# A change to a kernel

A Trainium2 kernel in raw Bass. Each change is traced through the code before it is run; then its result is given, and at the end why.

## The inputs

From the reference program:

~~~python
D_MODEL = 2048
BATCH = 1
SEQ = 512
DEPTH = 1
MLA_V_DIM = 128
MLA_HEADS = (D_MODEL // 2) // MLA_V_DIM
MLA_NOPE_DIM = 128
MLA_ROPE_DIM = 64
MLA_QK_DIM = MLA_NOPE_DIM + MLA_ROPE_DIM
Q_LORA_RANK = 512
KV_LORA_RANK = 512
ROPE_THETA = 10000.0
SWA_HEAD_DIM = 64
SWA_HEADS = (D_MODEL // 2) // SWA_HEAD_DIM
SWA_KV_HEADS = 2
SWA_GROUP = SWA_HEADS // SWA_KV_HEADS
WINDOW = 128
NUM_BUCKETS = 32
MAX_DISTANCE = 128
Q_BLOCK = 128
MIX_WIDTH = MLA_HEADS * MLA_V_DIM + SWA_HEADS * SWA_HEAD_DIM
D_FF = ((-(-8 * D_MODEL // 3)) + 255) // 256 * 256
IN_SIZES = (Q_LORA_RANK, KV_LORA_RANK, MLA_ROPE_DIM,
            SWA_HEADS * SWA_HEAD_DIM, SWA_KV_HEADS * SWA_HEAD_DIM, SWA_KV_HEADS * SWA_HEAD_DIM)
IN_WIDTH = sum(IN_SIZES)
RMS_EPS = 1e-6
NEG_INF = -1e30
kernel_name = "hymba_mla_swa_sink_t5_sandwich"
_drawn_inputs = setup_inputs
def setup_inputs(seed: int = 0) -> dict:
    key = jax.random.key(seed)
    ks = jax.random.split(key, 20)
    f32 = jnp.float32
    def w(k, shape, fan_in):
        return jax.random.normal(k, shape, f32) * fan_in ** -0.5
    def gain(k, shape):
        return 1.0 + 0.05 * jax.random.normal(k, shape, f32)
    x = jax.random.normal(ks[0], (BATCH, SEQ, D_MODEL), f32)
    positions = jnp.broadcast_to(jnp.arange(SEQ, dtype=jnp.int32)[None, :], (BATCH, SEQ))
    return {
        "x": x,
        "positions": positions,
        "g_mix_pre": gain(ks[1], (DEPTH, D_MODEL)),
        "w_in": w(ks[2], (DEPTH, D_MODEL, IN_WIDTH), D_MODEL),
        "g_cq": gain(ks[3], (DEPTH, Q_LORA_RANK)),
        "g_ckv": gain(ks[4], (DEPTH, KV_LORA_RANK)),
        "w_uq": w(ks[5], (DEPTH, Q_LORA_RANK, MLA_HEADS * MLA_QK_DIM), Q_LORA_RANK),
        "w_ukv": w(ks[6], (DEPTH, KV_LORA_RANK, MLA_HEADS * (MLA_NOPE_DIM + MLA_V_DIM)), KV_LORA_RANK),
        "sinks": 0.5 * jax.random.normal(ks[7], (DEPTH, SWA_HEADS), f32),
        "rel_bias": 0.5 * jax.random.normal(ks[8], (NUM_BUCKETS, SWA_HEADS), f32),
        "w_o": w(ks[9], (DEPTH, MIX_WIDTH, D_MODEL), MIX_WIDTH),
        "g_mix_post": gain(ks[10], (DEPTH, D_MODEL)),
        "g_ffn_pre": gain(ks[11], (DEPTH, D_MODEL)),
        "w_gate": w(ks[12], (DEPTH, D_MODEL, D_FF), D_MODEL),
        "w_up": w(ks[13], (DEPTH, D_MODEL, D_FF), D_MODEL),
        "w_down": w(ks[14], (DEPTH, D_FF, D_MODEL), D_FF),
        "g_ffn_post": gain(ks[15], (DEPTH, D_MODEL)),
    }
def setup_inputs(seed=0):
    import zlib
    import numpy as np
    out = dict(_drawn_inputs(seed))
    spreads = {}
    factors = {'sinks': 8.0}
    for name, (base, spread) in spreads.items():
        noise = np.random.default_rng([zlib.crc32(name.encode()), seed]).standard_normal(out[name].shape)
        drawn = base * np.exp(spread * noise) if base else spread * noise
        out[name] = __import__('jax').numpy.asarray(drawn.astype(out[name].dtype))
    for name, factor in factors.items():
        out[name] = (out[name] * factor).astype(out[name].dtype)
    return out
~~~

## The kernel

This version passes the check below. Parts that the changes do not touch are left out, as marked.

~~~python
import math
from contextlib import ExitStack
import numpy as np
import concourse.bass as bass
from concourse import mybir
F32 = mybir.dt.float32
F32R = mybir.dt.float32r
I32 = mybir.dt.int32
ALU = mybir.AluOpType
ACT = mybir.ActivationFunctionType
AX = mybir.AxisListType
P = 128
# ... lines 13 to 20 left out
NOPE = 128
# ... lines 22 to 30 left out
MLA_SCALE = 1.0 / math.sqrt(NOPE + ROPE)
# ... lines 32 to 35 left out
IN_PANELS = ([("ckv", j, C_KV + P * j) for j in range(KL)] + [("cq", j, C_Q + P * j) for j in range(KL)]
# ... lines 37 to 40 left out
Q_MLA = N_IN
# ... lines 42 to 45 left out
FF_PAIRS = FF_TILES // 2
ROUNDS = FF_PAIRS // 2
# ... lines 48 to 58 left out
    for _ in range(4):
# ... lines 60 to 66 left out
    half = NUM_BUCKETS // 2
# ... lines 68 to 76 left out
    half = ROPE // 2
    f = np.float32(ROPE_THETA) ** (-np.arange(half, dtype=np.float32) / np.float32(half))
    return np.tile(f.astype(np.float32), P // half)[:, None]
def build(nc, x, positions, g_mix_pre, w_in, g_cq, g_ckv, w_uq, w_ukv, sinks, rel_bias, w_o,
          g_mix_post, g_ffn_pre, w_gate, w_up, w_down, g_ffn_post, buckets, inv_freq, out):
    ctx = ExitStack()
    with ctx:
# ... lines 84 to 86 left out
        def sem(name):
            return ctx.enter_context(nc.semaphore(name))
# ... lines 89 to 167 left out
        w_slot = [[sb("w0a", 198, [P, 4, 512]), sb("w0b", 206, [P, 4, 512])],
# ... lines 169 to 173 left out
        xf_hi = [sb(f"xf_hi{i}", kb, [P, 8, 256], F32R) for i, kb in enumerate((118, 126, 134, 142, 158, 70, 54))]
# ... lines 175 to 244 left out
        x_tr = sem("x_tr")
        x_scaled = sem("x_scaled")
        x_sum = sem("x_sum")
        x_rstd = sem("x_rstd")
# ... lines 249 to 254 stand in the diff
        p1_copied = sem("p1_copied")
        c_added = sem("c_added")
        c_silu = sem("c_silu")
        c_gated = sem("c_gated")
# ... lines 259 to 326 left out
        wg_v = w_gate[0].rearrange("(k two p) n -> p two k n", p=P, two=2)
        wu_v = w_up[0].rearrange("(k two p) n -> p two k n", p=P, two=2)
# ... lines 329 to 333 left out
        def split_parts(q, slot):
# ... lines 335 to 340 left out
            for c0, w, a in ((0, NOPE, 0), (NOPE, ROPE, 2 * NOPE)):
                hi, lo = (k4(t, 384)[:, :, a:a + 2 * w].rearrange("p k (h n) -> p k h n", h=2)
# ... lines 343 to 361 left out
        def split_hi(q, slot):
# ... lines 363 to 368 left out
            for dst, src, _ in split_parts(q, slot):
                last = nc.scalar.activation(dst, src, ACT.Copy)
            last.then_inc(hi_ready, 1)
        def split_lo(q, slot):
            nc.vector.wait_ge(hi_ready, q + 1)
            for hi, src, dst in split_parts(q, slot):
                last = nc.vector.tensor_tensor(dst, src, f(hi), ALU.subtract)
# ... lines 376 to 378 left out
        MAXI, NEGM, SINKN, SINKE, TOTAL, RECI = range(6)
        def unit(u):
            return u // 4, u // 8, u % 4, (P if u % 4 == 0 else 0)
        def halves(u):
            first = 2 * u - (u + 3) // 4
            return [(kb, first + m) for m, kb in enumerate((1,) if u % 4 == 0 else (0, 1))]
# ... lines 385 to 406 left out
            group = 2 * half + cb // 2
            return 4 * group + 2 * (cb % 2) + t + 1
        def a11_raw(j):
# ... lines 410 to 418 stand in the diff
        FIRST_PAIR = [sum(CHUNKS[:c]) for c in range(len(CHUNKS) + 1)]
        ITERS = 2 * len(CHUNKS)
        PLAIN = 7 * (ITERS - 1)
        FORMS = PLAIN + 4
        PLAIN_BLOCKS = ((0, 0, 0), (1, 0, 1), (2, 1, 0), (3, 1, 1))
# ... lines 424 to 455 left out
        def hf(c, f_, j, h, t):
            if f_ < 6:
                part = hfs[f_][0][:, j, h, :]
            elif c == 0:
# ... lines 460 to 468 left out
        def xf(f_, h, kk, t):
            return (xf_hi, xf_lo)[h][f_][:, kk, P * t:P * t + P]
        def order(b):
            return (0, 5, 1, 2, 3, 4, 6) if b == 0 else (0, 1, 2, 3, 4, 5, 6)
        def unit_no(b, f_, v):
            return 28 * b + 4 * order(b).index(f_) + v_order(b, f_).index(v)
        def v_order(b, f_):
            return (2, 3, 0, 1) if (b, f_) == (0, 0) else (0, 1, 2, 3)
        def unit_place(u):
# ... lines 478 to 485 stand in the diff
            return (0, 1, 5, 2, 3, 4, 6) if b == 0 else (0, 1, 2, 3, 4, 5, 6)
        def c_count(b, k):
            return 7 * b + c_order(b).index(k) + 1
        def slots(b):
            return ((0, 2, 1), (1, 0, 2), (2, 1, 0))[b % 3]
# ... lines 491 to 497 stand in the diff
            slot, count = LOADS[b, what]
            return slot_in[slot][half], 32 * count
        def unit_source(b, f_, v):
            s1, s2, s3 = slots(b)
            if (b, f_) == (0, 1) and v >= 2:
                return w_early[:, 2 * v - 4:2 * v - 2, :]
            slot = (s1, s2, s2, s1, s3, s1 if b else s3, s2)[f_]
            return w_slot[slot][v // 2][:, 2 * (v % 2):2 * (v % 2) + 2, :]
        H_FORM = (3, 1, 2, 6, 5, 0, 4)
        def h_place(b, i):
            m = h_form(b, i)
            if b == ROUNDS - 1 and i > 0:
# ... lines 510 to 518 left out
        def three(out_ap, a, b, first, last):
            nc.tensor.matmul(out_ap, a[0], b[0], start=first, stop=False)
# ... lines 521 to 524 left out
        def _(sp_):
# ... lines 526 to 550 left out
            def load(b, what, half):
                slot, _ = LOADS[b, what]
                two, right = {"b11": (0, 0), "b12": (0, 1), "b22": (1, 1), "b21": (1, 0), "b21 first": (1, 0)}[what]
                n0 = 256 * b + right * (DFF // 2)
                for w_v, c0 in ((wg_v, 0), (wu_v, 256)):
                    sp_.dma_start(w_place(b, what, half)[:, :, c0:c0 + 256],
                                  w_v[:, two, 4 * half:4 * half + 4, n0:n0 + 256]).then_inc(slot_in[slot][half], 16)
# ... lines 558 to 587 left out
            def forms_stored(pairs):
# ... lines 589 to 592 left out
                if rounds == ROUNDS:
                    sp_.wait_ge(h_last_out[0], 16 * 4)
                    sp_.wait_ge(h_last_out[1], 16 * 2)
            def fetch_h(c, f_):
# ... lines 597 to 601 left out
                elif f_ < 6:
# ... lines 603 to 608 left out
            def store_form(b, i):
# ... lines 610 to 615 left out
                place, stored = h_place(b, i)
                sp_.dma_start(dst, f(place[:, :, :, :]).rearrange("p j h n -> p j (h n)")).then_inc(stored, 16)
            sp_.wait_ge(used, Q_FFN)
            load(0, "b21 first", 0)
            load(0, "b21 first", 1)
            load(0, "b12", 0)
# ... lines 622 to 624 left out
            for half in range(2):
                sp_.wait_ge(u_lo, unit_no(0, 5, 2 * half + 1) + 1)
                load(0, "b22", half)
            for b in range(ROUNDS):
                for f_ in order(b):
                    for v in range(4):
                        if v % 2 and f_ in (3, 4, 5, 6):
# ... lines 632 to 643 stand in the diff
                        if b > EXTRA and (f_, v) == (3, 0):
                            store_form(b - 1, -1)
                        if b and (f_, v) in STORE_AT:
                            store_form(b - 1, STORE_AT[f_, v])
                        if b == ROUNDS - 1 and (f_, v) == (5, 1):
# ... lines 649 to 651 left out
                        if b == ROUNDS - 1 and (f_, v) == (6, 0):
# ... lines 653 to 658 left out
            sp_.wait_ge(u_done, 28 * ROUNDS)
# ... lines 660 to 662 left out
            for n in range(PLAIN + 3):
                it, f_ = divmod(n, 7)
                if it + 1 < ITERS:
                    c, cb = (it + 1) // 2, (it + 1) % 2
                    if f_ in (1, 3, 4) or (f_ == 5 and n != 12):
# ... lines 668 to 670 left out
                        elif f_ == 3:
                            fetch_w(c, cb, 0, 0, w_b11, b11_in)
                        elif f_ == 4:
# ... lines 674 to 676 left out
                if n == 5:
                    store_form(ROUNDS - 1, -1)
                if 6 <= n < 13:
                    store_form(ROUNDS - 1, n - 6)
# ... lines 681 to 706 left out
        def _(pool):
# ... lines 708 to 727 left out
            for latent in range(2):
                for j in range(1, KL):
# ... lines 730 to 732 left out
                    nc.gpsimd.tensor_tensor(sq_sum[:, :], sq_sum[:, :], sqt[:, :], ALU.add).then_inc(sq_added, 1)
            pool.wait_ge(sumsq_c, 2)
            make(nc.gpsimd.memset(f(vpad[1][:]), 0.0))
            for u in range(UNITS):
# ... lines 737 to 739 left out
                nc.gpsimd.tensor_tensor(blk, blk, stat(u, RECI).unsqueeze(2).broadcast_to([P, 4, 256 - lo]),
                                        ALU.mult).then_inc(s_norm, 1)
            pool.wait_ge(s_out, UNITS)
            pool.wait_ge(used, N_IN)
            nc.gpsimd.memset(tri[:, :], 0.0).then_inc(made_m, 1)
            pool.wait_ge(made_m, 1)
            nc.gpsimd.affine_select(out=tri[:, 384:512], in_=tri[:, 384:512], compare_op=ALU.is_ge, fill=NEG,
# ... lines 747 to 752 stand in the diff
                if scale is None:
                    nc.scalar.activation(dst, src, ACT.Copy).then_inc(act_h, 1)
                else:
                    nc.scalar.activation(dst, src, ACT.Copy, scale=scale).then_inc(act_h, 1)
# ... lines 757 to 764 left out
            def root_of(t0, t1, n):
                act.wait_ge(mean_done, n)
                nc.scalar.activation(root[:, t0:t1], mean[:, t0:t1], ACT.Sqrt).then_inc(root_done, 1)
# ... lines 768 to 778 left out
            nc.scalar.activation(ss4[:, 0, 0:1], ones[:, 0:1], ACT.Copy)
            act.wait_ge(gain_cols, 1)
            for c in range(KD):
                if c in (2, 6):
# ... lines 783 to 785 left out
                    nc.scalar.activation(whi[0][:, ks], raw[0][:, ks],
                                         ACT.Copy).then_inc((first_hi, hi_ready)[half], 1)
# ... lines 788 to 803 left out
            def split_queries_hi(gh, half):
                nc.scalar.activation(qs[gh % 2][0][:, half, :], sq[:, 2 * gh + half, :],
                                     ACT.Copy).then_inc(q_hi, 1)
# ... lines 807 to 811 left out
            def window(s):
                def value_out():
                    if s >= 4:
                        u = s - 4
                        gh, _, n, _ = unit(u)
                        act.wait_ge(s_pv, u + 1)
                        nc.scalar.activation(mix_s[:, 2 * gh:2 * gh + 2, P * n:P * n + P],
                                             bank[7][:, 0:256].rearrange("p (c n) -> p c n", c=2),
                                             ACT.Copy).then_inc(s_out, 1)
                if 3 <= s < UNITS + 3:
# ... lines 822 to 824 left out
                    for kb, h in halves(u):
                        act.wait_ge(s_t, h + 1)
                        nc.scalar.activation(spt[u % 2][0][:, kb, :], half_bank(h), ACT.Copy).then_inc(s_hi, 1)
                if s < UNITS:
                    gh, _, n, lo = unit(s)
# ... lines 830 to 845 left out
            for q in range(N_IN):
                what, j, _ = IN_PANELS[q]
# ... lines 848 to 864 left out
                if q == 2:
                    act.wait_ge(angle_done, 1)
                    nc.scalar.activation(sin_t[:, :], ang[:, :], ACT.Sin).then_inc(sines, 1)
                    nc.scalar.activation(kk[:, :], ang[:, :], ACT.Sin, scale=0.5).then_inc(sines, 1)
# ... lines 869 to 902 left out
            def exponentials(h):
                act.wait_ge(m_neg, h + 1)
                for i in range(TB):
                    blk = mp[h % 2][:, i, 0:P * (i + 1)]
                    nc.scalar.activation(blk, blk, ACT.Exp, bias=stat(h, NEGM)[:, i:i + 1],
                                         scale=MLA_SCALE, accum_out=stat(h, TOTAL)[:, i:i + 1]
                                         ).then_inc(m_exp, 1)
            def transposed_hi(h):
                if h >= 2:
                    act.wait_ge(m_pv, h - 1)
                for i, (o, w) in enumerate(PT_PARTS):
                    act.wait_ge(m_t, 3 * h + i + 1)
                    nc.scalar.activation(mpt[h % 2][0][:, o:o + w], bank[4 + i][:, 0:w],
                                         ACT.Copy).then_inc(m_hi, 1)
            def head_out(h):
                act.wait_ge(m_pv, h + 1)
                nc.scalar.activation(mix_m[:, h, :], value_bank(h), ACT.Copy).then_inc(m_out, 1)
# ... lines 920 to 980 left out
            def x_copies(half, j):
                for kk in range(4 * j, 4 * j + 4):
# ... lines 983 to 986 left out
                    for e in range(2):
                        place = ((a11_raw(j), x_raw(4, j)), (x_raw(1, j), x_raw(6, j)))[half][e]
                        nc.scalar.activation(place[:, kk % 4, :], bank[4 + kk % 4][:, 256 * e:256 * e + 256], ACT.Copy,
                                             scale=gffn[:, 2 * kk + e:2 * kk + e + 1]).then_inc(x_scaled, 1)
            def x_form_hi(f_, j=0):
                if f_ in (0, 5):
                    act.wait_ge(x_scaled, 16)
                    raw_form = (x_a11 if f_ == 0 else x_a12)[:, :, :]
                    nc.scalar.activation(xf_hi[f_][:, :, :], raw_form, ACT.Copy).then_inc(x_hi, 1)
# ... lines 996 to 1004 stand in the diff
                nc.scalar.activation(early_hi[u][:, :, :], unit_source(0, 0, 2 + u), ACT.Copy).then_inc(u_hi, 1)
            for i in range(O_PANELS):
                half, g, j, cb, kg = o_panel(i)
# ... lines 1008 to 1022 left out
            def split_unit_hi(b, f_, v):
                u = unit_no(b, f_, v)
                if u >= 5:
                    act.wait_ge(u_done, u - 2)
                elif u == 2:
                    act.wait_ge(used, Q_FFN)
                else:
                    act.wait_ge(lo_ready, Q_FFN)
# ... lines 1031 to 1037 stand in the diff
            def copy_p1(b):
                act.wait_ge(u_done, 28 * b + 4)
                if b:
                    act.wait_ge(h_tr, 4 * b - 1)
                else:
                    act.wait_ge(x1_out, 16 * TB)
                nc.scalar.activation(c_p1[:, :, :], product_bank(b, 0)[:, :, :], ACT.Copy).then_inc(p1_copied, 1)
            def silu(b, i):
                c, rows, _ = h_block(i)
                act.wait_ge(c_added, max(c_count(b, k) for k in (3, 4, 5, 6)[:i + 1]))
                act.wait_ge(x_rstd, 1)
                nc.scalar.activation(c[:, 0, 0:256], c[:, 0, 0:256], ACT.Silu, scale=rstd[:, 2 * rows:2 * rows + 1])
                nc.scalar.activation(c[:, 1, 0:256], c[:, 1, 0:256], ACT.Silu,
                                     scale=rstd[:, 2 * rows + 1:2 * rows + 2]).then_inc(c_silu, 1)
            def take_ht(b, i):
# ... lines 1053 to 1057 left out
                nc.scalar.activation(ht[:, h_block(i)[2], :, :],
                                     pair_[(7 * b + 3 + i) % 4][:, 0, :].rearrange("p (j n) -> p j n", j=2),
                                     ACT.Copy).then_inc(ht_taken, 1)
            def form_of_h_hi(b, i):
# ... lines 1062 to 1065 left out
                place, stored = h_place(b, i)
                if (b < ROUNDS - 1 or i <= 0) and m >= 2:
                    act.wait_ge(stored, 16 * (m // 2))
                nc.scalar.activation(place[:, :, 0, :], h_source(i), ACT.Copy).then_inc(h_hi, 1)
# ... lines 1070 to 1118 left out
            for b in range(1, ROUNDS):
# ... lines 1120 to 1145 left out
                            form_of_h_hi(b - 1, H_HI_AT[f_, v])
            def form_hi(n):
                it, f_, c, cb, np_ = product(n)
                if n < 2:
# ... lines 1150 to 1156 stand in the diff
                    act.wait_ge(d_done, n - 3)
                if n == 15:
                    act.wait_ge(h_last_out[0], 16 * 4)
                if n == 16:
                    act.wait_ge(h_last_out[1], 16 * 2)
                    act.wait_ge(h_lo, forms_before(ROUNDS))
                if f_ in SUM_OF:
                    act.wait_ge(d_sum, 4 * it + SUM_OF[f_] + 1)
                elif f_ == 0:
                    act.wait_ge(b11_in, 16 * (it + 1))
                elif f_ == 4:
# ... lines 1168 to 1170 left out
                nc.scalar.activation(ring(ring_hi, n), weights_form(f_, np_), ACT.Copy).then_inc(d_hi, 1)
            def product_copy(n):
                _, f_, _, cb, _ = product(n)
                act.wait_ge(d_done, n + 1)
                nc.scalar.activation(y_of(f_, cb), pair_[product_pair(n)][:, :, :], ACT.Copy).then_inc(d_copied, 1)
            def plain_hi(n):
                act.wait_ge(d_done, n - 3)
                act.wait_ge((b11_in, b21_in, b12_in, b22_in)[n - PLAIN], 16 * ITERS)
                nc.scalar.activation(ring(ring_hi, n), plain_form(n)[:, :, :], ACT.Copy).then_inc(d_hi, 1)
# ... lines 1180 to 1184 left out
            for n in range(PLAIN):
# ... lines 1186 to 1189 left out
                if n == 0:
                    take_ht(ROUNDS - 1, 1)
                    silu(ROUNDS - 1, 2)
                if n == 1:
                    take_ht(ROUNDS - 1, 2)
                if n == 2:
                    silu(ROUNDS - 1, 3)
# ... lines 1197 to 1232 left out
        def _(dve):
# ... lines 1234 to 1238 left out
            def sub_lo(dst, src, hi):
                lows[0] += 1
                dve.wait_ge(act_h, lows[0])
                nc.vector.tensor_tensor(dst, src, f(hi), ALU.subtract).then_inc(act_l, 1)
            def scaled_lo(dst, src, g, hi):
                lows[0] += 1
                dve.wait_ge(act_h, lows[0])
                nc.vector.scalar_tensor_tensor(out=dst, in0=src, scalar=g, in1=f(hi), op0=ALU.mult,
                                               op1=ALU.subtract).then_inc(act_l, 1)
# ... lines 1248 to 1256 left out
            def norm_column(col, count):
                dve.wait_ge(sumsq_x, TB * count)
                nc.vector.tensor_scalar(mean, ssum, 1.0 / D, EPS, ALU.mult, ALU.add).then_inc(mean_done, 1)
# ... lines 1260 to 1268 left out
            for c in range(KD):
                if c in (2, 6):
# ... lines 1271 to 1273 left out
                    nc.vector.tensor_tensor(wlo[0][:, ks], raw[0][:, ks], f(whi[0][:, ks]),
                                            ALU.subtract).then_inc((first_lo, lo_ready)[half], 1)
# ... lines 1276 to 1283 left out
            nc.vector.tensor_scalar(brow[:, :], bank[6][0:16, 0:BIAS_W], 1.0 / SWA_SCALE, None,
                                    ALU.mult).then_inc(brow_ready, 1)
# ... lines 1286 to 1322 left out
            def window(s):
# ... lines 1324 to 1329 left out
                if s < UNITS:
                    gh, _, n, lo = unit(s)
# ... lines 1332 to 1350 left out
                if s >= 3:
                    u = s - 3
                    for kb, h in halves(u):
                        dve.wait_ge(s_hi, h + 1)
                        nc.vector.tensor_tensor(spt[u % 2][1][:, kb, :], half_bank(h),
                                                f(spt[u % 2][0][:, kb, :]), ALU.subtract).then_inc(s_lo, 1)
                if 4 < s < 12 and s % 4 in (1, 2):
                    split_queries_lo(s // 4 + 1, s % 4 - 1)
            for q in range(N_IN):
                what, j, _ = IN_PANELS[q]
# ... lines 1361 to 1410 left out
            def rotate(src, n):
# ... lines 1412 to 1414 left out
                nc.vector.tensor_tensor(t_a[:, :], t_a[:, :], t_b[:, :], ALU.add).then_inc(r_done, 1)
# ... lines 1416 to 1418 left out
            def maxima(h):
# ... lines 1420 to 1423 left out
                for i in range(TB):
                    w = P * (i + 1)
                    dve.wait_ge(m_qk, 4 * h + i + 1)
                    nc.vector.tensor_tensor_reduce(
                        mp[h % 2][:, i, 0:w], bank[i][:, 0:w], tri[:, 384 - P * i:512], 1.0, -3e38,
                        ALU.add, ALU.max, stat(h, MAXI)[:, i:i + 1]).then_inc(m_max, 1)
                dve.wait_ge(m_max, 4 * h + 4)
                nc.vector.tensor_scalar(stat(h, NEGM), stat(h, MAXI), -MLA_SCALE, None,
                                        ALU.mult).then_inc(m_neg, 1)
            def probabilities(h):
                dve.wait_ge(m_exp, 4 * h + 4)
                link(nc.vector.reciprocal(stat(h, RECI), stat(h, TOTAL)))
                for i in range(TB):
                    blk = mp[h % 2][:, i, 0:P * (i + 1)]
                    nc.vector.tensor_scalar(blk, blk, stat(h, RECI)[:, i:i + 1], None,
                                            ALU.mult).then_inc(m_norm, 1)
            def transposed_lo(h):
                for i, (o, w) in enumerate(PT_PARTS):
                    dve.wait_ge(m_hi, 3 * h + i + 1)
                    nc.vector.tensor_tensor(mpt[h % 2][1][:, o:o + w], bank[4 + i][:, 0:w],
                                            f(mpt[h % 2][0][:, o:o + w]), ALU.subtract).then_inc(m_lo, 1)
# ... lines 1445 to 1487 left out
            def group_rstd(t0, t1, n_squares, n_root, n_rstd, meanwhile):
                c = slice(t0, t1)
                dve.wait_ge(o_sq, n_squares)
                link(nc.vector.tensor_reduce(ssum[:, c], ss4[:, c, :], AX.X, ALU.add))
                nc.vector.tensor_scalar(mean[:, c], ssum[:, c], 1.0 / D, EPS, ALU.mult,
                                        ALU.add).then_inc(mean_done, 1)
# ... lines 1494 to 1498 left out
            def mix_take(half, cb, t):
                dve.wait_ge(o_sq, mix_squared(half, cb, t))
                nc.vector.tensor_tensor(mixn[:, t, 512 * cb:512 * cb + 512], o_block(half, cb, t),
                                        gpost[:, 512 * cb:512 * cb + 512], ALU.mult).then_inc(o_taken, 1)
            def residual(t):
                half = t // 2
                dve.wait_ge(x_again, 32 * half + 32)
                dve.wait_ge(o_taken, 8 if t < 2 else 13 + t)
                nc.vector.scalar_tensor_tensor(out=x1[half][:, t % 2, :], in0=mixn[:, t % 2, :],
# ... lines 1508 to 1515 stand in the diff
                    last = nc.vector.tensor_tensor(s3, a11, a21, ALU.subtract)
# ... lines 1517 to 1528 stand in the diff
                if f_ in (0, 5):
                    raw_form = (x_a11 if f_ == 0 else x_a12)[:, :, :]
                    dst, hi = xf_lo[f_][:, :, :], f(xf_hi[f_][:, :, :])
                else:
# ... lines 1533 to 1540 stand in the diff
                hi, lo = unit_place(u)
                nc.vector.tensor_tensor(lo[:, :, :], unit_source(b, f_, v), f(hi[:, :, :]),
                                        ALU.subtract).then_inc(u_lo, 1)
            def weight_sum(b, form, half):
                s1, s2, s3 = (w_slot[slot][half][:, :, :] for slot in slots(b))
                t1 = w_early[:, :, :] if (b, half) == (0, 1) else s2
                if form == 1:
                    dve.wait_ge(*loaded(b, "b11", half))
                    dve.wait_ge(*loaded(b, "b12", half))
                    nc.vector.tensor_tensor(t1, t1, s1, ALU.subtract).then_inc(g_sum, 1)
                elif form == 2:
                    dve.wait_ge(*loaded(b, "b22", half))
                    dve.wait_ge(u_lo, unit_no(b, 1, 2 * half + 1) + 1)
# ... lines 1554 to 1567 stand in the diff
            for i in range(2, O_PANELS - 2):
                half, g, j, cb, kg = o_panel(i)
                split_lo(Q_OUT + i + 2, (Q_OUT + i) % 2)
                if i == 6:
# ... lines 1572 to 1583 left out
                if i == 29:
                    weight_sum(0, 1, 1)
            def c_sum(b, k):
                p1, u, v, w = (t[:, :, :] for t in (c_p1, c_u, c_v, c_w))
                dst, a, f_ = ((u, p1, 2), (v, u, 1), (w, u, 3), (u, v, 3), (v, v, 4), (p1, p1, 5), (w, w, 6))[k]
                dve.wait_ge(u_done, unit_no(b, max(f_, 2) if b or f_ != 5 else 2, 3) + 1)
                if k == 0:
                    dve.wait_ge(p1_copied, b + 1)
                else:
# ... lines 1593 to 1599 stand in the diff
                for t in range(2):
                    last = nc.vector.scalar_tensor_tensor(
                        out=c[:, t, 0:256], in0=c[:, t, 256:512], scalar=rstd[:, 2 * rows + t:2 * rows + t + 1],
                        in1=c[:, t, 0:256], op0=ALU.mult, op1=ALU.mult)
                last.then_inc(c_gated, 1)
            def form_of_h_sum(b, k):
                a11, a12, a21, a22 = (ht[:, m, :, :] for m in range(4))
                s3, s2 = h_s34[:, :, :], h_s2[:, :, :]
# ... lines 1608 to 1616 left out
                dst, a, c, op = ((s3, a11, a21, ALU.subtract), (a21, a21, a22, ALU.add), (s2, a22, s3, ALU.subtract),
                                 (s3, a12, s2, ALU.subtract))[k]
                nc.vector.tensor_tensor(dst, a, c, op).then_inc(h_sum, 1)
            def form_of_h_lo(b, i):
                m = h_form(b, i)
                dve.wait_ge(h_hi, m + 1)
                place, _ = h_place(b, i)
                nc.vector.tensor_tensor(place[:, :, 1, :], h_source(i), f(place[:, :, 0, :]),
                                        ALU.subtract).then_inc(h_lo, 1)
# ... lines 1626 to 1640 left out
            x_sum_of(S3_0)
            x_sum_of(S1_0)
            first_units(1, 2, 3)
            x_form_lo(1, 0)
            weight_sum(0, 1, 0)
            first_units(1, 3, 4)
            x_sum_of(S2_0)
            x_sum_of(S3_1)
            x_sum_of(S1_1)
            first_units(2, 0, 1)
# ... lines 1651 to 1671 stand in the diff
            x_form_lo(4, 0)
            dve.wait_ge(sumsq_x, 3 * TB)
            link(nc.vector.tensor_reduce(ssum, ss4[:, :, 0:2], AX.X, ALU.add))
            nc.vector.tensor_scalar(mean, ssum, 1.0 / D, EPS, ALU.mult, ALU.add).then_inc(mean_done, 1)
# ... lines 1676 to 1684 left out
            inverse_root(mean, root, y0, yy, cc_, rstd).then_inc(x_rstd, 1)
            dve.wait_ge(x_rstd, 1)
            first_units(5, 1, 2)
            x_form_lo(6, 1)
# ... lines 1689 to 1697 stand in the diff
            c_sum(0, 4)
            first_units(6, 3, 4)
            for b in range(1, ROUNDS):
                for f_ in range(7):
                    for v in range(4):
                        at = (f_, v)
                        split_unit_lo(b, f_, v)
                        if at in ((0, 0), (0, 2)):
                            weight_sum(b, 1, v // 2)
# ... lines 1707 to 1712 left out
                        if at in ((1, 1), (1, 3)):
                            weight_sum(b, 2, v // 2)
                        if at == (1, 2):
                            gate(b - 1, 3)
                        if at in ((2, 0), (2, 2)):
                            weight_sum(b, 3, v // 2)
# ... lines 1719 to 1731 left out
                        if at in ((5, 1), (5, 3)):
                            weight_sum(b, 6, v // 2)
# ... lines 1734 to 1745 left out
            def form_sum(n):
                it, f_, c, cb, np_ = product(n)
                b11, b12, b22, b21, t2 = (w[:, 0:np_, :] for w in (w_b11, w_b12, w_b22, w_b21, w_t2))
                sums = 4 * it + SUM_OF[f_]
                if f_ == 1:
                    dve.wait_ge(b11_in, 16 * (it + 1))
                    dve.wait_ge(b12_in, 16 * (it + 1))
                    nc.vector.tensor_tensor(b12, b12, b11, ALU.subtract).then_inc(d_sum, 1)
                elif f_ == 2:
# ... lines 1755 to 1758 left out
                    nc.vector.tensor_tensor(t2, b22, b12, ALU.subtract).then_inc(d_sum, 1)
                elif f_ == 3:
                    dve.wait_ge(d_sum, sums)
                    dve.wait_ge(d_lo, 7 * it + 1)
                    nc.vector.tensor_tensor(b11, t2, b11, ALU.subtract).then_inc(d_sum, 1)
                else:
# ... lines 1765 to 1767 left out
                    nc.vector.tensor_tensor(t2, b21, t2, ALU.subtract).then_inc(d_sum, 1)
            def form_lo(n):
                it, f_, c, cb, np_ = product(n)
                dve.wait_ge(d_hi, n + 1)
                nc.vector.tensor_tensor(ring(ring_lo, n), weights_form(f_, np_), f(ring(ring_hi, n)),
                                        ALU.subtract).then_inc(d_lo, 1)
            def plain_lo(n):
                dve.wait_ge(d_hi, n + 1)
                nc.vector.tensor_tensor(ring(ring_lo, n), plain_form(n)[:, :, :], f(ring(ring_hi, n)),
                                        ALU.subtract).then_inc(d_lo, 1)
            def product_add(n):
# ... lines 1779 to 1781 left out
                nc.vector.tensor_tensor(a, a, pair_[product_pair(n)][:, :, :], ALU.add).then_inc(d_added, 1)
            def combine(cb, k):
# ... lines 1784 to 1790 left out
                nc.vector.tensor_tensor(y_of(a, cb), y_of(a, cb), y_of(b, cb), ALU.add).then_inc(y_mixed, 1)
            def block_add(q):
# ... lines 1793 to 1795 left out
                nc.vector.tensor_tensor(a, a, pair_[product_pair(PLAIN + q)][:, :, :], ALU.add).then_inc(d_added, 1)
            def row_add(t, half):
                dve.wait_ge(d_done, PLAIN + 2 + 2 * (t - 2) + half + 1)
                a = y_part(t, half)[:, 512:1024]
                nc.vector.tensor_tensor(a, a, pair_[product_pair(PLAIN + 2 + half)][:, t - 2, :],
                                        ALU.add).then_inc(d_added, 1)
            def y_times_gain(t, half, cb):
# ... lines 1803 to 1805 left out
                nc.vector.tensor_tensor(a, a, g, ALU.mult).then_inc(gained, 1)
# ... lines 1807 to 1887 left out
        def _(pe):
# ... lines 1889 to 1891 left out
            def transposed_and_multiplied(src, before, wait_src, w_panel, operand):
                hi, lo = k16(whi[w_panel % 2]), k16(wlo[w_panel % 2])
# ... lines 1894 to 1933 left out
            def window(s):
# ... lines 1935 to 1965 left out
                if s >= 4:
# ... lines 1967 to 1971 left out
                    for m, (kb, e, h) in enumerate(parts):
                        pe.wait_ge(s_lo, h + 1)
                        c0 = 64 - 64 * e
# ... lines 1975 to 1979 left out
            for q in range(1, N_IN):
# ... lines 1981 to 1985 left out
                hi, lo = k16(whi[q % 2]), k16(wlo[q % 2])
# ... lines 1987 to 2008 left out
            def rotary_queries(p):
# ... lines 2010 to 2013 left out
                hi, lo = k4(whi[q % 2], 384), k4(wlo[q % 2], 384)
# ... lines 2015 to 2018 left out
            def queries(p, hh):
# ... lines 2020 to 2022 left out
                hi, lo = k4(whi[q % 2], 384), k4(wlo[q % 2], 384)
                for k in range(KL):
                    c0 = NOPE * hh
# ... lines 2026 to 2028 left out
            def keys_of(p, hh):
                hi, lo = k4(whi[(Q_MLA + 1) % 2]), k4(wlo[(Q_MLA + 1) % 2])
                for k in range(KL):
                    c0 = 256 * hh
# ... lines 2033 to 2035 left out
            def values_of(p, t, b):
                hi, lo = k4(whi[(Q_MLA + 1) % 2]), k4(wlo[(Q_MLA + 1) % 2])
# ... lines 2038 to 2087 left out
            def out_product(i, k, t):
                half, g, j, cb, kg = o_panel(i)
                q = Q_OUT + i
                hi, lo = k4(whi[q % 2]), k4(wlo[q % 2])
# ... lines 2092 to 2244 left out
            def plain_part(n, t, inner):
                c = len(CHUNKS) - 1
                _, rows, right = PLAIN_BLOCKS[n - PLAIN]
                form = PLAIN + 2 * right + inner
                dst = bank[2 * product_pair(n) + t]
                for k in range(CHUNKS[c]):
# ... lines 2251 to 2255 left out
                    first, end = (inner, k) == (0, 0), (inner, k) == (1, CHUNKS[c] - 1)
# ... lines 2257 to 2290 left out
~~~

## The check

Each version is built for the chip and then run in the instruction-level simulator with its race detector on. The run must end, and the outputs must be finite and agree with the reference within bounds. A version can fail by a data race, a semaphore race, a deadlock, NaN or inf, wrong values, a read of memory that it has not written, or a refusal by the build. The simulator fills memory that was never written with NaN and refuses most reads of bytes that still belong to an earlier tile. The race detector takes semaphore waits and drains, with what follows from them, as order. Queue order serves between TensorE's matmuls and transposes, except in the row-tile case below; on another engine it does not order a compute instruction's write after an earlier compute instruction's read, whatever the distance. It also counts as data races, when nothing orders them, two engines on one PSUM bank and 32-partition quadrant, reads included; two matmuls from different row tiles of one tiling mode into one bank and quadrant; and two Pool instructions in which different Q7 cores both read or both write the same 16 partitions, the cores being counted from each operand's start partition. A wait on an engine's compute instruction covers its earlier compute instructions. Most reads of SBUF or PSUM bytes last written under another tensor's name are refused, padding included.

## Change 1, to the kernel above

~~~diff
--- before.py
+++ after.py
@@ -249,6 +249,9 @@
         x_hi = sem("x_hi")
         x_lo = sem("x_lo")
         g_sum = sem("g_sum")
+        s4_in = [sem(f"s4_in{i}") for i in range(2)]
+        t3_in = [sem(f"t3_in{i}") for i in range(2)]
+        t4_in = [sem(f"t4_in{i}") for i in range(2)]
         u_hi = sem("u_hi")
         u_lo = sem("u_lo")
         u_done = sem("u_done")
@@ -410,9 +413,8 @@
             return x_a11[:, 4 * j:4 * j + 4, :]
         def x_raw(f_, j):
             return {1: x_a21, 2: x_s2, 3: x_s3, 4: x_a12, 6: x_a22}[f_][:, 4 * j:4 * j + 4, :]
-        S3_0, S1_0, S2_0, S3_1, S1_1, S4_0, S2_1, S4_1 = range(1, 9)
-        SUMS_DONE = {(1, 0): S1_0, (1, 1): S1_1, (2, 0): S2_0, (2, 1): S2_1, (3, 0): S3_0, (3, 1): S3_1,
-                     (4, 0): S4_0, (4, 1): S4_1}
+        S3_0, S1_0, S2_0, S3_1, S1_1, S2_1 = range(1, 7)
+        SUMS_DONE = {(1, 0): S1_0, (1, 1): S1_1, (2, 0): S2_0, (2, 1): S2_1, (3, 0): S3_0, (3, 1): S3_1}
         def x_count(f_, j):
             return {0: 1, 5: 2}[f_] if f_ in (0, 5) else 3 + 2 * (1, 2, 3, 4, 6).index(f_) + j
         CHUNKS = (2, 4, 4, 4, 4, 4)
@@ -478,8 +480,10 @@
             if u < 2:
                 return early_hi[u], early_lo[u]
             return unit_hi[u % 3], unit_lo[u % 3]
+        def sums_before(b):
+            return 8 * b - 4 if b else 0
         def t1_count(b, half):
-            return (2, 1)[half] if b == 0 else 8 * b + half + 1
+            return (2, 1)[half] if b == 0 else sums_before(b) + half + 1
         def product_bank(b, f_):
             return pair_[(7 * b + order(b).index(f_)) % 4]
         def c_order(b):
@@ -491,7 +495,7 @@
         LOADS = {}
         for b_ in range(ROUNDS):
             s1_, s2_, s3_ = slots(b_)
-            for what_, slot_ in ((("b11", s1_), ("b21 first", s3_), ("b12", s2_), ("b22", s3_), ("b21", s1_)) if b_ == 0
+            for what_, slot_ in ((("b11", s1_), ("b21 first", s3_), ("b12", s2_), ("b22", s3_)) if b_ == 0
                                  else (("b11", s1_), ("b12", s2_), ("b22", s3_), ("b21", s1_))):
                 LOADS[b_, what_] = slot_, sum(LOADS[key][0] == slot_ for key in LOADS) + 1
         def loaded(b, what, half):
@@ -632,12 +636,14 @@
                             if b or f_ != 5:
                                 sp_.wait_ge(u_lo, unit_no(b, f_, v) + 1)
                             if f_ == 3:
-                                load(b, "b21", v // 2)
+                                if b:
+                                    load(b, "b21", v // 2)
                             elif b + 1 < ROUNDS:
                                 if f_ == 4:
                                     load(b + 1, "b11", v // 2)
                                 if f_ == (5 if b else 6):
-                                    sp_.wait_ge(g_sum, 8 * b + 7 + v // 2)
+                                    if b:
+                                        sp_.wait_ge(g_sum, sums_before(b) + 7 + v // 2)
                                     load(b + 1, "b12", v // 2)
                                 if f_ == 6:
                                     load(b + 1, "b22", v // 2)
@@ -747,6 +753,31 @@
                                     base=0, pattern=[[-1, P]], channel_multiplier=1).then_inc(made_m, 1)
             for t in mp:
                 nc.gpsimd.memset(t[:, 2, 384:512], 0.0).then_inc(made_m, 1)
+            def add_t2_to_b11(half):
+                s1, s2, _ = slots(0)
+                pool.wait_ge(u_lo, unit_no(0, 0, 2 * half + 1) + 1)
+                pool.wait_ge(g_sum, half + 3)
+                nc.gpsimd.dma_start(w_slot[s1][half][:, :, :], w_slot[s2][half][:, :, :],
+                                    accum_op=ALU.add).then_inc(t3_in[half], 16)
+            def add_b21_to_t2(half):
+                place = w_slot[slots(0)[1]][half]
+                pool.wait_ge(u_lo, unit_no(0, 2, 2 * half + 1) + 1)
+                pool.wait_ge(t3_in[half], 16)
+                for w_v, c0 in ((wg_v, 0), (wu_v, 256)):
+                    for k in (0, 2):
+                        nc.gpsimd.dma_start(place[:, k:k + 2, c0:c0 + 256],
+                                            w_v[:, 1, 4 * half + k:4 * half + k + 2, 0:256],
+                                            accum_op=ALU.add).then_inc(t4_in[half], 16)
+            def add_s2_to_a12(j):
+                pool.wait_ge(x_lo, x_count(5, 0))
+                pool.wait_ge(x_sum, (S2_0, S2_1)[j])
+                nc.gpsimd.dma_start(x_raw(4, j), x_raw(2, j), accum_op=ALU.add).then_inc(s4_in[j], 16)
+            add_s2_to_a12(0)
+            add_t2_to_b11(0)
+            add_s2_to_a12(1)
+            add_t2_to_b11(1)
+            for half in range(2):
+                add_b21_to_t2(half)
         @block.scalar
         def _(act):
             def copy_hi(dst, src, scale=None):
@@ -996,9 +1027,15 @@
                     return
                 if f_ == 6:
                     act.wait_ge(x_scaled, 16 + 8 * j + 8)
+                elif f_ == 4:
+                    act.wait_ge(s4_in[j], 16)
                 else:
                     act.wait_ge(x_sum, SUMS_DONE[f_, j])
-                nc.scalar.activation(xf_hi[f_][:, 4 * j:4 * j + 4, :], x_raw(f_, j), ACT.Copy).then_inc(x_hi, 1)
+                hi = xf_hi[f_][:, 4 * j:4 * j + 4, :]
+                if f_ == 2:
+                    nc.scalar.activation(hi, x_raw(f_, j), ACT.Copy, scale=-1.0).then_inc(x_hi, 1)
+                else:
+                    nc.scalar.activation(hi, x_raw(f_, j), ACT.Copy).then_inc(x_hi, 1)
             def split_early_hi(u):
                 act.wait_ge(x1_out, 32)
                 act.wait_ge(*loaded(0, "b11", 1))
@@ -1031,7 +1068,10 @@
                 if f_ == 1:
                     act.wait_ge(g_sum, t1_count(b, v // 2))
                 elif f_ in (2, 3, 6):
-                    act.wait_ge(g_sum, 8 * b + {2: 2, 3: 4, 6: 6}[f_] + v // 2 + 1)
+                    if b == 0 and f_ != 2:
+                        act.wait_ge((t3_in if f_ == 3 else t4_in)[v // 2], 16 if f_ == 3 else 64)
+                    else:
+                        act.wait_ge(g_sum, sums_before(b) + {2: 2, 3: 4, 6: 6}[f_] + v // 2 + 1)
                 else:
                     act.wait_ge(*loaded(b, {0: "b11", 4: "b22", 5: "b21" if b else "b21 first"}[f_], v // 2))
                 nc.scalar.activation(unit_place(u)[0][:, :, :], unit_source(b, f_, v), ACT.Copy).then_inc(u_hi, 1)
@@ -1150,7 +1190,7 @@
                     act.wait_ge(u_done, 28 * ROUNDS - 8)
                 elif n < 4:
                     act.wait_ge(u_lo, 28 * ROUNDS - 4)
-                    act.wait_ge(g_sum, 8 * ROUNDS)
+                    act.wait_ge(g_sum, sums_before(ROUNDS))
                 elif n == 14:
                     act.wait_ge(d_done, 12)
                 else:
@@ -1508,8 +1548,8 @@
                                                scalar=rstd[:, t:t + 1], in1=x1[half][:, t % 2, :], op0=ALU.mult,
                                                op1=ALU.add).then_inc(x1_ready, 1)
             def x_sum_of(which):
-                j = {S3_0: 0, S1_0: 0, S2_0: 0, S4_0: 0}.get(which, 1)
-                a11, a12, a21, a22 = a11_raw(j), x_raw(4, j), x_raw(1, j), x_raw(6, j)
+                j = int(which > S2_0)
+                a11, a21, a22 = a11_raw(j), x_raw(1, j), x_raw(6, j)
                 s2, s3 = x_raw(2, j), x_raw(3, j)
                 if which in (S3_0, S3_1):
                     dve.wait_ge(x_scaled, 16 + 8 * j + 8)
@@ -1517,12 +1557,9 @@
                 elif which in (S1_0, S1_1):
                     dve.wait_ge(x_sum, which - 1)
                     last = nc.vector.tensor_tensor(a21, a21, a22, ALU.add)
-                elif which in (S2_0, S2_1):
+                else:
                     dve.wait_ge(x_sum, (S3_0, S3_1)[j])
-                    last = nc.vector.tensor_tensor(s2, a22, s3, ALU.subtract)
-                else:
-                    dve.wait_ge(x_sum, (S2_0, S2_1)[j])
-                    last = nc.vector.tensor_tensor(a12, a12, s2, ALU.subtract)
+                    last = nc.vector.tensor_tensor(s2, s3, a22, ALU.subtract)
                 last.then_inc(x_sum, 1)
             def x_form_lo(f_, j=0):
                 dve.wait_ge(x_hi, x_count(f_, j))
@@ -1533,8 +1570,13 @@
                     a = slice(4 * j, 4 * j + 4)
                     raw_form, dst, hi = x_raw(f_, j), xf_lo[f_][:, a, :], f(xf_hi[f_][:, a, :])
                     if f_ != 1:
-                        dve.wait_ge(x_sum, (S4_0, S4_1)[j])
-                nc.vector.tensor_tensor(dst, raw_form, hi, ALU.subtract).then_inc(x_lo, 1)
+                        dve.wait_ge(x_sum, (S2_0, S2_1)[j])
+                if f_ == 2:
+                    dve.wait_ge(s4_in[j], 16)
+                    nc.vector.scalar_tensor_tensor(out=dst, in0=raw_form, scalar=-1.0, in1=hi, op0=ALU.mult,
+                                                   op1=ALU.subtract).then_inc(x_lo, 1)
+                else:
+                    nc.vector.tensor_tensor(dst, raw_form, hi, ALU.subtract).then_inc(x_lo, 1)
             def split_unit_lo(b, f_, v):
                 u = unit_no(b, f_, v)
                 dve.wait_ge(u_hi, u + 1)
@@ -1554,14 +1596,15 @@
                     dve.wait_ge(g_sum, t1_count(b, half))
                     if (b, half) == (0, 0):
                         dve.wait_ge(used, Q_FFN)
-                    nc.vector.tensor_tensor(s2, s3, t1, ALU.subtract).then_inc(g_sum, 1)
+                    a, c = (s3, t1) if b else (t1, s3)
+                    nc.vector.tensor_tensor(s2, a, c, ALU.subtract).then_inc(g_sum, 1)
                 elif form == 3:
-                    dve.wait_ge(g_sum, 8 * b + half + 3)
+                    dve.wait_ge(g_sum, sums_before(b) + half + 3)
                     dve.wait_ge(u_lo, unit_no(b, 0, 2 * half + 1) + 1)
                     nc.vector.tensor_tensor(s1, s2, s1, ALU.subtract).then_inc(g_sum, 1)
                 else:
                     dve.wait_ge(*loaded(b, "b21", half))
-                    dve.wait_ge(g_sum, 8 * b + half + 5)
+                    dve.wait_ge(g_sum, sums_before(b) + half + 5)
                     dve.wait_ge(u_lo, unit_no(b, 2, 2 * half + 1) + 1)
                     nc.vector.tensor_tensor(s2, s1, s2, ALU.subtract).then_inc(g_sum, 1)
             mix_lo(1)
@@ -1593,7 +1636,9 @@
                     dve.wait_ge(c_added, c_count(b, k) - 1)
                 if b and k < 3:
                     dve.wait_ge(h_tr, 4 * b - 4 + (1, 2, 4)[k])
-                nc.vector.tensor_tensor(dst, a, product_bank(b, f_)[:, :, :], ALU.add).then_inc(c_added, 1)
+                turned = b == 0 and f_ in (2, 3)
+                nc.vector.tensor_tensor(dst, a, product_bank(b, f_)[:, :, :],
+                                        ALU.subtract if turned else ALU.add).then_inc(c_added, 1)
             def gate(b, i):
                 c, rows, _ = h_block(i)
                 dve.wait_ge(c_silu, 4 * b + i + 1)
@@ -1651,21 +1696,17 @@
             x_form_lo(1, 1)
             first_units(2, 1, 2)
             weight_sum(0, 2, 0)
-            x_sum_of(S4_0)
             first_units(2, 2, 3)
             x_sum_of(S2_1)
             x_form_lo(2, 0)
             first_units(2, 3, 4)
-            x_sum_of(S4_1)
             weight_sum(0, 2, 1)
             first_units(3, 0, 1)
             x_form_lo(2, 1)
             first_units(3, 1, 2)
-            weight_sum(0, 3, 0)
             first_units(3, 2, 3)
             x_form_lo(3, 0)
             first_units(3, 3, 4)
-            weight_sum(0, 3, 1)
             first_units(4, 0, 1)
             x_form_lo(3, 1)
             first_units(4, 1, 2)
@@ -1689,9 +1730,7 @@
             first_units(5, 2, 3)
             c_sum(0, 2)
             c_sum(0, 3)
-            weight_sum(0, 6, 0)
             first_units(5, 3, 4)
-            weight_sum(0, 6, 1)
             first_units(6, 0, 2)
             gate(0, 0)
             first_units(6, 2, 3)
~~~

### Trace

1. The diff, hunk by hunk:
- 249: six semaphores, `s4_in`, `t3_in`, `t4_in`, two each.
- 410: `S4_0`/`S4_1` removed; the x sums are renumbered 1..6.
- 478: `sums_before(b)` is 0 at b=0, else 8b-4; `t1_count` uses it.
- 491: `(0,"b21")` leaves `LOADS`.
- 632: SP skips the round-0 b21 load and the round-0 `g_sum` wait before the next b12.
- 747: Pool issues accumulating DMAs: s2 into a12, T2 slot into b11 slot, DRAM b21 into T2 slot.
- 996: ACT form 4 waits `s4_in`; form 2 gets scale -1.
- 1031, 1150: new ACT waits and `g_sum` counts.
- 1508, 1517, 1533: s2 changes sign; DVE S4 is dropped; lo of form 2 changes.
- 1554: weight form 2 changes sign at b=0; counts change.
- 1593: `c_sum` subtracts for f_ 2, 3 at b=0.
- 1651, 1689: DVE calls for S4 and weight forms 3 and 6 of round 0 are removed.

2. Algebra of x. Before, s3=a11-a21 and s2=a22-s3. Now `tensor_tensor(s2, s3, a22, ALU.subtract)` holds -S2. S4 = a12-S2 = a12+(-S2), which is the DMA add. Form 2 hi is Copy with scale -1, giving the rounded S2; lo is (-1)*raw - hi = S2-hi. The operand stays S2 with the old sign, and later rounds reuse it unchanged.

3. Algebra of weights, b=0. T1=b12-b11. `a, c = (t1, s3)` gives T1-b22 = -T2. The DMA into s1 gives b11-T2, the negative of the old s2-s1. The DMA of b21 into s2 gives b21-T2, the old form 6. So products 2 and 3 are negated and 6 is not. In `c_sum`, products 2 (k=0) and 3 (k=2 and 3) are read, and `turned` covers f_ in (2,3). All three uses subtract, with `a` first. Signs close.

4. Does the DRAM source match b21? The old load used two=1, n0=0, k rows 4*half..4*half+3. The new one uses `w_v[:, 1, 4*half+k : +2, 0:256]` for k=0,2 and c0=0,256. Four disjoint blocks cover `[P,4,512]`, each element once. Each adds 16, so full is 64, the value ACT waits on. An intermediate count is never waited on.

5. `g_sum`. Round 0 increments: form 1 half 1 (1), form 1 half 0 (2), form 2 half 0 (3), form 2 half 1 (4). `t1_count(0,·)`=(2,1) holds. ACT form 2 waits 0+2+half+1 = 3, 4. Round 1 starts at 4: T1 5/6, T2 7/8, T3 9/10, T4 11/12; ACT f_=6 waits 4+6+1=11. SP waits 4+7=11 for half 0. The end is 8*ROUNDS-4 = `sums_before(ROUNDS)`. Consistent.

6. T3 DMA: who still uses the b11 slot? Slots(0)=(0,2,1), so s1 is slot 0 and s2 slot 2. Half 0 waits u_lo ≥ unit_no(0,0,1)+1: `v_order` is (2,3,0,1), index 3, so 4. Half 1 waits index 1, so 2. Each DVE lo follows its ACT hi through `u_hi`, so both reads are finished. The weight_sum form 1 reads of s1 are counts 1 and 2, below the waited 3/4, which also orders the -T2 write. In half 1 T1 sits in `w_early`, while form 2 still writes `w_slot[s2][1]`, the DMA source. Those bytes are written.

7. T4 DMA: it overwrites s2. Unit form 2 reads end at u_lo unit_no(0,2,2*half+1)+1, and the T3 DMA's own read of s2 ends at `t3_in[half]` ≥ 16. The Trainium skill (DMA: Bandwidth & Descriptors) warns that an accumulate reads and later writes its bytes, and that only the full completion increment orders another access; both waits are for full counts.

8. S4 DMA: it needs a12 read by form 5 first. `x_lo ≥ x_count(5,0)`=2 covers form 0 and form 5 lo, hence their hi and all 16 scale copies that wrote a12. `x_sum` ≥ 3 or 6 covers s2. Could a lo write destroy s2 first, if the low part lies over the raw one? lo(2,j) waits `s4_in[j]`. lo(3,0) now waits only S2_0, but it follows lo(2,1) on DVE, which waited `s4_in[1]`, and lo(2,0) before it took `s4_in[0]`. Forms 4 and 6 come later still. The weaker wait exposes nothing on a12 or s2.

9. Renumbering: `int(which > S2_0)` gives 0 for 1..3, 1 for 4..6. The calls run S3_0, S1_0, S2_0, S3_1, S1_1, S2_1, matching counts 1..6. S1 waits which-1: 1 and 4. S1_j still follows S3_j before overwriting a21.

10. Deadlock question. Pool order: S4(0), T3(0), S4(1), T3(1), T4(0), T4(1). Does DVE's lo(2,0) hang, being before weight_sum(0,2,1)? It needs `s4_in[0]`, Pool's first DMA, needing only x_lo 2 and S2_0; lo(1,0), count 3, already went by. lo(2,1) needs `s4_in[1]`: Pool must pass T3(0), which needs g_sum 3 and u_lo 4, both earlier in DVE, then S2_1, also earlier. The first argument of `first_units` appears to be a position: 2 is form 1, 3 is form 2, 4 is form 3, since otherwise `first_units(2,2,3)` would precede its own sum in the passing code. Position 4 needs `t3_in[0]`, already issuable. Position 6 needs `t4_in`, which waits u_lo of form 2, position 3. No cycle.

11. SP reloads. Slots(1)=(1,0,2). b11 of round 1 goes to slot 1 after form 4 units are read, and b22's earlier reader, form 2, is done. b12 goes to slot 0 at f_==6 after u_lo of form 6, later than the form 3 units and the T3 DMA. b22 goes to slot 2 after T4 is read. The removed g_sum wait guarded a DVE read of s1 that no longer exists. `LOADS` counts are rebuilt: slot 0 is b11=1, then round 1's b12=2, and `loaded` waits 64, matching four 16s. No printed b=0 call asks for `(0,"b21")`; unit 5 uses "b21 first".

12. Legality. Accumulating DMAs are allowed only from GpSimd, as the same skill page states, and these are issued there, SBUF to SBUF and DRAM to SBUF, dim 0 the partitions. The T3 run is 2048 elements per partition, equal to the 2048 that the page gives as the CCE maximum. The descriptor scratch is the concern: `w0b` starts at 206 with 8 KiB, ending at 214, above the usual 208. The placement base and scratch size are in left-out lines, so no refusal follows. Splitting the T4 loads by k keeps each DMA at 256 runs.

13. The DVE `scalar_tensor_tensor` has an immediate scalar and SBUF inputs on 128 partitions. `c_sum` reads a single PSUM input as before. Six semaphores are a small growth; the total cannot be formed.

14. Weighing: signs, counts and orders close. The riskiest access is the accumulate of b21 over T2, closed by `pool.wait_ge(t3_in[half], 16)` together with the `u_lo` wait. Residual doubt lies in the scratch for Pool DMAs. The forecast is a pass.

Verdict before the run: it passes the check (chance of passing: 80 in 100).

### Result

The version passed the check. It also gave the right result on a Trainium2 chip.

## Why change 1 passed

A near version was refused by the build:

~~~text
ValueError: This dma_start needs 65 read and 33 write descriptors per DMA engine (16 in use): one per contiguous run of the last dimension (two reads per run, because it accumulates), plus one for the semaphore. On the nc.gpsimd queue each engine's descriptor ring holds 63 (dynamic_dma_scratch_size / 16 - 1). Split it into several dma_starts, or make the runs longer. Too many descriptors (out, then in_) for APs w2a_154 and in_w_gate with shapes [128, 4, 256] and [128, 4, 256]; aps [[2048, 128], [512, 4], [1, 256]] and [[5632, 128], [1441792, 4], [1, 256]]
  line 2324, in kernel: build(nc, *args, out)
  line 712, in build: @block.gpsimd
  line 778, in _: add_b21_to_t2(half)
[cut]
~~~

From that version to this one:

~~~diff
--- before.py
+++ after.py
@@ -765,6 +765,8 @@
                 pool.wait_ge(t3_in[half], 16)
                 for w_v, c0 in ((wg_v, 0), (wu_v, 256)):
-                    nc.gpsimd.dma_start(place[:, :, c0:c0 + 256], w_v[:, 1, 4 * half:4 * half + 4, 0:256],
-                                        accum_op=ALU.add).then_inc(t4_in[half], 16)
+                    for k in (0, 2):
+                        nc.gpsimd.dma_start(place[:, k:k + 2, c0:c0 + 256],
+                                            w_v[:, 1, 4 * half + k:4 * half + k + 2, 0:256],
+                                            accum_op=ALU.add).then_inc(t4_in[half], 16)
             def add_s2_to_a12(j):
                 pool.wait_ge(x_lo, x_count(5, 0))
@@ -1068,5 +1070,5 @@
                 elif f_ in (2, 3, 6):
                     if b == 0 and f_ != 2:
-                        act.wait_ge((t3_in if f_ == 3 else t4_in)[v // 2], 16 if f_ == 3 else 32)
+                        act.wait_ge((t3_in if f_ == 3 else t4_in)[v // 2], 16 if f_ == 3 else 64)
                     else:
                         act.wait_ge(g_sum, sums_before(b) + {2: 2, 3: 4, 6: 6}[f_] + v // 2 + 1)
@@ -1571,4 +1573,5 @@
                         dve.wait_ge(x_sum, (S2_0, S2_1)[j])
                 if f_ == 2:
+                    dve.wait_ge(s4_in[j], 16)
                     nc.vector.scalar_tensor_tensor(out=dst, in0=raw_form, scalar=-1.0, in1=hi, op0=ALU.mult,
                                                    op1=ALU.subtract).then_inc(x_lo, 1)
~~~

It holds because each accumulating Pool DMA fits its descriptor ring. The deciding rule comes from the message: two reads per contiguous run when accumulating, one write per run, one more each side for the semaphore, and 63 entries per engine.

The near version moved `place[:, :, c0:c0 + 256]` whole. That is 128 × 4 = 512 runs over 16 engines, 32 each, so 65 reads and 33 writes: refused. This version has `for k in (0, 2):` and `place[:, k:k + 2, c0:c0 + 256]`: 256 runs, 16 each, so 33 reads and 17 writes. The split doubles the DMAs per half from two to four, so ACT's wait rises from 32 to 64. Keeping 32 would admit a partly landed sum (not run).

`add_t2_to_b11` is called before the refused call and was accepted. Its whole-slot operand is likely merged into one run per partition, giving 17 reads.

Order holds through `pool.wait_ge(t3_in[half], 16)` and the `u_lo` wait: b21 lands on the T2 slot only after form 2 was split and the T3 DMA read it. The signs close through `turned`. The near version also lacked `dve.wait_ge(s4_in[j], 16)`; its build stopped first, so that omission was not run.

The trace in hindsight. The forecast was right. Steps 3, 6 and 7 decided values and order, and their counts recompute.

Step 8 is false at "all 16 scale copies that wrote a12": of those 16, 8 write a12 through `x_raw(4, j)` and 8 write a11.

Step 12 counted "256 runs" correctly but never turned them into descriptors per engine, 33 reads against 63, so the sharpest build limit stayed open. The result settles its scratch doubt. The message's 63 implies a scratch of 1024 bytes here, where the Trainium skill (SBUF) describes a 16 KiB carveout.

Step 10 read `first_units` from left-out lines by inference; step 8's question of which places overlap also rests on left-out lines.

To carry over. When a load becomes an accumulating Pool DMA, count the contiguous runs per engine, take two reads per run plus one, and compare with the ring size. If the DMA is split, recount the full semaphore value its reader waits for.
